# A change to a kernel

A Trainium2 kernel in raw Bass. Each change is traced through the code before it is run; then its result is given, and at the end why.

## The inputs

From the reference program:

~~~python
D_MODEL = 1024
BATCH = 1
SEQ = 512
DEPTH = 2
GRID_W = 64
CTX_LEN = 256
D_MIX = D_MODEL
D_FOURIER = D_MIX // 2
FOURIER_GROUPS = 8
FOURIER_GW = D_FOURIER // FOURIER_GROUPS
D_MLSTM = D_MIX - D_FOURIER
MLSTM_HEADS = 4
MLSTM_HD = D_MLSTM // MLSTM_HEADS
N_GATE = 4 * MLSTM_HEADS
D_IN = D_FOURIER + 2 * D_MLSTM + N_GATE
CONV_K = 3
CHUNK = 128
D_FF = 2816
N_MOD = 9
FFN_RES = 0.5
EPS = 1e-6
kernel_name = "hybrid_fourier_mlstm_macaron_dit"
_drawn_inputs = setup_inputs
def setup_inputs(seed: int = 0) -> dict:
    key = jax.random.key(seed)
    ks = jax.random.split(key, 20)
    nrm = lambda k, shape, s: jax.random.normal(k, shape, jnp.float32) * s
    forget_bias = jnp.linspace(3.0, 6.0, MLSTM_HEADS, dtype=jnp.float32)
    gb = nrm(ks[14], (DEPTH, 4, MLSTM_HEADS), 0.1)
    gb = gb + jnp.stack([jnp.zeros_like(forget_bias), forget_bias,
                         jnp.zeros_like(forget_bias), forget_bias])[None]
    return {
        "x": nrm(ks[0], (BATCH, SEQ, D_MODEL), 1.0),
        "c": nrm(ks[1], (BATCH, D_MODEL), 1.0),
        "ctx": nrm(ks[2], (BATCH, CTX_LEN, D_MODEL), 1.0),
        "c_ctx": nrm(ks[3], (D_MODEL,), 1.0),
        "w_ada": nrm(ks[4], (DEPTH, D_MODEL, N_MOD * D_MODEL), 0.5 * D_MODEL ** -0.5),
        "b_ada": nrm(ks[5], (DEPTH, N_MOD * D_MODEL), 0.02),
        "norm_w": 1.0 + nrm(ks[6], (DEPTH, 6, D_MODEL), 0.05),
        "w_ff_in": nrm(ks[7], (DEPTH, 2, D_MODEL, 2 * D_FF), D_MODEL ** -0.5),
        "w_ff_out": nrm(ks[8], (DEPTH, 2, D_FF, D_MODEL), D_FF ** -0.5),
        "w_in": nrm(ks[9], (DEPTH, D_MODEL, D_IN), D_MODEL ** -0.5),
        "w_fmix": nrm(ks[10], (DEPTH, FOURIER_GROUPS, FOURIER_GW, FOURIER_GW), FOURIER_GW ** -0.5),
        "conv_w": nrm(ks[11], (DEPTH, CONV_K, CONV_K, D_MLSTM), (CONV_K * CONV_K) ** -0.5),
        "conv_b": nrm(ks[12], (DEPTH, D_MLSTM), 0.02),
        "w_qkv": nrm(ks[13], (DEPTH, 3, MLSTM_HEADS, MLSTM_HD, MLSTM_HD), MLSTM_HD ** -0.5),
        "gate_b": gb,
        "mlstm_norm_w": 1.0 + nrm(ks[15], (DEPTH, D_MLSTM), 0.05),
        "w_out": nrm(ks[16], (DEPTH, D_MIX, D_MODEL), D_MIX ** -0.5),
    }
def setup_inputs(seed=0):
    import zlib
    import numpy as np
    out = dict(_drawn_inputs(seed))
    spreads = {}
    factors = {'conv_b': 3.072, 'mlstm_norm_w': 4.469}
    for name, (base, spread) in spreads.items():
        noise = np.random.default_rng([zlib.crc32(name.encode()), seed]).standard_normal(out[name].shape)
        drawn = base * np.exp(spread * noise) if base else spread * noise
        out[name] = __import__('jax').numpy.asarray(drawn.astype(out[name].dtype))
    for name, factor in factors.items():
        out[name] = (out[name] * factor).astype(out[name].dtype)
    return out
~~~

## The kernel

This version passes the check below. Parts that the changes do not touch are left out, as marked.

~~~python
from contextlib import ExitStack, contextmanager
import numpy as np
import concourse.bass as bass
from concourse import mybir
F32 = mybir.dt.float32
F32R = mybir.dt.float32r
BF16 = mybir.dt.bfloat16
ALU = mybir.AluOpType
ACT = mybir.ActivationFunctionType
AX_X = mybir.AxisListType.X
P = 128
D = 1024
KC = D // P
# ... lines 14 to 20 left out
GW = 384
GT = GW // P
SLOT = 2048
HB = 512
# ... lines 25 to 29 left out
HG = FC * GW
A_H = XN
A_YS = A_H + 8 * GW
# ... lines 33 to 38 left out
A_CONV = A_H + HG + 8 * GW
# ... lines 40 to 113 left out
def build(nc, x_in, w_ada0, w_ada_t, c_row_in, norm_w, w_ff_in, w_ff_out, w_in, w_gates, w_out, w_qkv, cvec_in, gate_b_in,
          b_col_in, nw_col_in, convw_in, convb_in, hn_w_in, fmix_in, dft_l_in, dft_c_in, dft_g_in, tri_in, out):
    ctx = ExitStack()
    with ctx:
# ... lines 118 to 125 left out
        hj_hi = [sb(f"hj_hi{i}", [P, GW], F32R) for i in range(4)]
        hj_lo = [sb(f"hj_lo{i}", [P, GW], F32R) for i in range(4)]
# ... lines 128 to 130 left out
        acc = sb("acc", [P, 2, HB])
# ... lines 132 to 135 left out
        ident = sb("ident", [P, P])
# ... lines 137 to 144 left out
        m_scale = sb("m_scale", [P, KC, 2])
        m_shift = sb("m_shift", [P, KC, 2])
# ... lines 147 to 152 left out
        ps = ctx.enter_context(nc.psum_tensor("ps", [P, 8, 512], F32))
# ... lines 154 to 173 left out
        def in_parts(sub, groups):
            if not sub["final"]:
                return [(2 * g, 0, g * GW, GW) for g in groups]
# ... lines 177 to 179 left out
        def gate_out(sub, f, part):
            b, col, _, wd = part
# ... lines 182 to 195 left out
        xab = at(A_XAB, NT * P).rearrange("p (t n) -> p t n", t=NT)
        place = {"gate": A_GATE, "head": A_HEAD}
        def small(n, which="gate", end=A_DFTG):
            place[which] += n
            assert place[which] <= end
            return at(place[which] - n, n)
        ab = at(A_GATE, 256)
        g16 = small(NT * 16)
        g_abs = small(48).rearrange("p (a h) -> p a h", h=4)
        lfs = small(64).rearrange("p (d k h) -> p d k h", d=2, k=8)
        igs = small(64).rearrange("p (d k h) -> p d k h", d=2, k=8)
        b_tok = small(64)
        r_tok = small(64)
        r_row = small(P)
        cm_row = small(P)
        m_row = small(P)
        nm_row = small(P)
        d_row = small(P)
        rw_row = small(P)
        p0 = small(6 * 64)
        rmax0, btot0, m0, mprev0, mlast0, dec0 = (p0[0:1, 64 * i:64 * i + 64] for i in range(6))
        cols = small(4)
        dec = small(64)
        em_arg = small(64)
        wi, em, wst = (small(48).rearrange("p (d t h) -> p d t h", d=2, t=NT) for _ in range(3))
        def head(n):
            return small(n, "head", XN)
        qT, kT = head(TOK), head(TOK)
        ktok = head(TOK).rearrange("p (t n) -> p t n", t=NT)
        vtok = head(NT * HV).rearrange("p (t n) -> p t n", t=NT)
        wv = head(NT * HV).rearrange("p (t n) -> p t n", t=NT)
        wt = head(TOK).rearrange("p (t n) -> p t n", t=NT)
        cst = head(NT * HV).rearrange("p (k n) -> p k n", k=NT)
        num = wv
        bn = small(NT * 6).rearrange("p (t n) -> p t n", t=NT)
        mv = small(NT * 2).rearrange("p (t n) -> p t n", t=NT)
        den = small(4 * NT).rearrange("p (a t) -> p a t", a=4)
        def hsum(h):
# ... lines 234 to 240 stand in the diff
            "y_sq y_done std1 x_new std2 rs2 xs xT modded xn_hi xn_done "
            "gated gate_in dft_in rows_sb rows_mm out_dma dve act_ms act_ms2 "
            "win_evac mix_const g_cp g_tok g_abs g_exp g_ln g_lf g_b g_r g_rT g_rmx g_rr g_m g_dec g_bc g_rows g_T g_arg g_w "
            "ab_mm ab_sb fold folded xab_mm xab_sb f_mm f_sb conv conv_silu "
            "qkv_mm qkv_sb st_mm mb_mm wt_sb wv_sb cloc_mm cst_sb p_sb io_mm comb hvar hstd hn hnT mix_done"
        ).split():
            S[name] = ctx.enter_context(nc.semaphore("s_" + name))
        S["ada_first"] = [ctx.enter_context(nc.semaphore(f"s_ada_first{i}")) for i in range(4)]
        S["ada0_raw"] = [ctx.enter_context(nc.semaphore(f"s_ada0_raw{i}")) for i in range(8)]
        N_SLOTS = SUBS[-1]["slot"] + SUBS[-1]["in_slots"] + SUBS[-1]["k_slots"]
        block = ctx.enter_context(nc.Block())
        def in_steps(sub, loop, per):
            n0 = sub["slot"]
            done = LEAD
            for l, h0, count in sub["ada_in"]:
                with loop(count, per[0]) as i:
                    for s in range(2):
                        yield (i * 2 + (done + s), i * 2 + (n0 + done + s), i * 2 + (done + s), s, (l, i, h0, l * HALVES + h0),
                               (0, 1))
                done += 2 * count
            if done < FC:
                with loop((FC - done) // 2, per[1]) as i:
                    for s in range(2):
                        yield i * 2 + (done + s), i * 2 + (n0 + done + s), i * 2 + (done + s), s, None, (0, 1)
            for k in range(FC, FC + LEAD):
                half = None
                if sub["ada_tail"]:
                    l, h0 = sub["ada_tail"]
                    half = (l, 0, h0, l * HALVES + h0)
                yield k, n0 + k, k - FC, k % 2, half, (1,)
        def out_steps(sub, g, loop, per):
            k = sub["k_slots"]
            n0 = sub["slot"] + sub["in_slots"] + g * k
            s = 0
            if g == 0:
                if sub["ada_out"]:
                    l, h = sub["ada_out"]
                    for i in range(2):
                        for u in range(4):
                            yield i * 4 + u, n0 + i * 4 + u, i * 4 + u, (l, h + i, l * HALVES + h + i), u, None
                    s = 8
                else:
                    for s in range(2):
                        yield s, n0 + s, s, None, None, None
                    s = 2
            while g == 1 and s < min(norm_stages(sub, 0), k):
                yield s, n0 + s, s, None, None, s
                s += 1
            pairs = (k - 1 - s) // 2
            if pairs > 1:
                with loop(pairs, per) as i:
                    for u in range(2):
                        yield i * 2 + (s + u), i * 2 + (n0 + s + u), s + u, None, None, None
                s += 2 * pairs
            while s < k:
                yield s, n0 + s, s, None, None, None
                s += 1
        def psum_tile(i):
            return ps[:, 2 * i:2 * i + 2, :].rearrange("p b n -> p (b n)")
        def norm_work(sub, g, s):
            n = sub["groups"][g]
            a, b, t, c = s, s - 1, s - 2, s - 3
            lo = c if g == 0 else s - 4
            if sub["kind"] == "ffn" and g == 0 and not sub["final"]:
                t = t // 2 if t % 2 == 0 else -1
                c = lo = c // 2 if c % 2 == 0 else -1
            if sub["kind"] == "mix" and g == 0:
                b, t, c, lo = s, s - 1, s - 1, s - 1
            if sub["final"]:
                b = t = c = lo = -1
            return [i if 0 <= i < n else None for i in (a, b, t, c, lo)]
        def norm_stages(sub, g):
            if sub["kind"] == "ffn" and g == 0 and not sub["final"]:
                return 2 * sub["groups"][g] + 2
            if sub["kind"] == "mix" and g == 0:
                return sub["groups"][g] + 1
# ... lines 317 to 322 stand in the diff
            m, n0 = sub["mix"], sub["slot"]
            outs = tiles_of(sub)
            n_out = sum(sub["groups"])
            ctx_out = n_out == NT
            def evac(ch):
                n = n0 + ch // 2 + (1 if ch >= 4 else 0)
                act.wait_ge(S["w_used"], 2 * n + ch % 2 + 1 + START)
                for g in range(2):
                    w = GW if ch < 4 else sub["groups"][g] * P
                    dst = xmT[:, ch, g * GW:g * GW + w] if ch < 4 else mixT[:, g, ch - 4, 0:w]
                    b = ch % 3
                    src = ps[:, b + 3 * g, 0:w] if ch < 4 or ctx_out else ps[:, b, g * GW:g * GW + w]
                    ins = nc.scalar.activation(dst, src, ACT.Sigmoid if ch >= 8 else ACT.Copy)
                ins.then_inc(S["win_evac"], 1)
            def conv_silu(h):
                act.wait_ge(S["conv"], 4 * m + h + 1)
                nc.scalar.activation(convT[:, h, :], convT[:, h, :], ACT.Silu).then_inc(S["conv_silu"], 1)
            def split(s):
                split_w(n0 + s, (n0 + s) % 2, KC * 16 if s == 2 else SLOT)
            evac(0)
            evac(1)
            split(2)
            evac(2)
            evac(3)
            split(3)
            conv_silu(0)
            split(4)
            evac(4)
            act.wait_ge(S["g_abs"], m + 1)
            nc.scalar.activation(g_abs, g_abs, ACT.Exp, scale=-1.0).then_inc(S["g_exp"], 1)
            act.wait_ge(S["g_exp"], m + 1)
            nc.scalar.activation(g_abs, g_abs, ACT.Ln, bias=ones[:, 0:1]).then_inc(S["g_ln"], 1)
            conv_silu(1)
            evac(5)
            split(5)
            evac(6)
            conv_silu(2)
            evac(7)
            split(6)
# ... lines 362 to 379 left out
            def take(dst, src, scale, signal):
                nc.scalar.activation(dst, src, ACT.Copy, scale=scale).then_inc(S[signal], 1)
            def project(h, a):
                dst, b0 = ((qT, 0), (kT, 2), (ktok, 4), (vtok, 0))[a]
                act.wait_ge(S["qkv_mm"], 4 * (4 * m + h) + a + 1)
                for g in range(2):
                    w = (len(outs[g]) if a == 0 else GT) * P
                    src = ps[:, b0 + g, 0:w]
                    if a < 2:
                        to = dst[:, g * GW:g * GW + w]
# ... lines 390 to 392 left out
                    ins = nc.scalar.activation(to, src, ACT.Copy, scale=float(HD) ** -0.5 if a in (1, 2) else 1.0)
                ins.then_inc(S["qkv_sb"], 1)
            def weights(h, d):
# ... lines 396 to 399 left out
                for t in outs[0] + outs[1]:
                    col = scan_col(d, scan_k(d, t), h)
                    ins = nc.scalar.activation(wt[:, t, :], ps[:, 2 + t // GT, (t % GT) * P:(t % GT + 1) * P], ACT.Exp,
                                               bias=r_tok[:, col:col + 1])
                ins.then_inc(S["wt_sb"], 1)
            for h in range(HEADS):
# ... lines 406 to 418 left out
                nc.scalar.activation(mixT[:, 0, h, :], ps[:, 7, 0:GW], ACT.Copy)
                ins = nc.scalar.activation(mixT[:, 1, h, 0:P], ps[:, 7, GW:512], ACT.Copy)
                if ctx_out:
                    ins = nc.scalar.activation(mixT[:, 1, h, P:GW], ps[:, 6, 0:CTX], ACT.Copy)
# ... lines 423 to 426 left out
                nc.scalar.activation(den[:, 0, 0:n_out], mv[:, 0:n_out, 1], ACT.Sqrt, bias=eps[:, 0:1]).then_inc(S["hstd"], 1)
        def mixer_dve(dve, own, sub, split_w, first_out):
# ... lines 429 to 431 left out
            link = own.link
            g5 = g16.rearrange("p (t d b h) -> p t d b h", t=NT, d=2, b=2)
            v8 = lambda a: a.rearrange("p (d c) -> p d c", d=2)
            def split(s):
                split_w(n0 + s, (n0 + s) % 2, KC * 16 if s == 2 else SLOT)
# ... lines 437 to 455 left out
            def gates_copy():
                dve.wait_ge(S["w_used"], 2 * (n0 + 3) + START)
                nc.vector.tensor_copy(acc[0:16, :, 0:GW], ps[0:16, 6:8, 0:GW]).then_inc(S["g_cp"], 1)
# ... lines 459 to 557 left out
            def combine(h, d):
                md = 2 * (4 * m + h) + d
                dve.wait_ge(S["io_mm"], md + 1)
                for g in range(2):
# ... lines 562 to 567 left out
                    if g == 0:
                        own.mark(ins)
# ... lines 570 to 612 left out
        def head_out(pe, sub, h):
# ... lines 614 to 617 left out
            for t in range(n_out):
                ins = nc.tensor.transpose(ps[:, 6 + t // GT, (t % GT) * P:(t % GT + 1) * P], hsum(h)[:, t, :], ident[:])
            ins.then_inc(S["hnT"], 1)
        def mixer_pe(pe, sub, turn_late, banks_free):
# ... lines 622 to 626 left out
            def chunk(ch, groups):
# ... lines 628 to 634 left out
                for k in range(KC):
                    for i, (w, xx) in enumerate(((hi, xn_hi), (hi, xn_lo), (lo, xn_hi))):
                        for g in groups:
                            wd = GW if ch < 4 or ctx_out else SEQ
                            ins = mm(ps[:, ch % 3 + 3 * g, 0:wd], w[:, k, c * P:(c + 1) * P], xx[:, k, g * GW:g * GW + wd],
# ... lines 640 to 658 left out
            for k in range(KC):
                for i, (xx, w) in enumerate(((xn_hi, hi), (xn_lo, hi), (xn_hi, lo))):
                    for g in range(2):
                        ins = mm(ps[0:16, 6 + g, 0:GW], w[:, k, :], xx[:, k, g * GW:(g + 1) * GW],
# ... lines 663 to 666 left out
            for t in range(NT):
                ins = nc.tensor.transpose(ps[:, 7, t * 16:t * 16 + 16], acc[0:16, t // GT, (t % GT) * P:(t % GT + 1) * P], ident[0:16, 0:16])
# ... lines 669 to 677 left out
            nc.tensor.transpose(ps[0:64, 7, 224:352], r_tok, ident[:]).then_inc(S["g_rT"], 1)
            chunk(7, out_groups)
            pe.wait_ge(S["g_rmx"], m + 1)
            mm(ps[0:1, 7, 352:416], cols[0:64, 2:3], ident[0:64, 0:64], start=True, stop=True).then_inc(S["g_rr"], 1)
# ... lines 682 to 688 left out
            for i, row in enumerate((m_row, d_row, rw_row)):
                ins = nc.tensor.transpose(ps[:, 7, 64 * i:64 * i + 64], row[0:64], ident[0:64, 0:64])
# ... lines 691 to 693 left out
            def project(h, a):
                for g in range(2):
                    if a < 2:
                        w = (len(outs[g]) if a == 0 else GT) * P
                        ins = mm(ps[:, 2 * a + g, 0:w], qkv_w[:, a, h, :], convT[:, h, g * GW:g * GW + w], start=True, stop=True)
# ... lines 699 to 704 left out
            def maxima(h, d):
                for g in range(2):
                    nt = len(outs[g])
                    mm(ps[:, 2 + g, 0:nt * P], ident_bf[:], mask[:, d, :].unsqueeze(1).to_broadcast([P, nt, P]), start=True, stop=False)
                    for i, t in enumerate(outs[g]):
                        col = scan_col(d, scan_k(d, t), h)
                        ins = mm(ps[:, 2 + g, i * P:(i + 1) * P], ident[0:64, col:col + 1].to_broadcast([64, P]), nm_row[0:64],
# ... lines 712 to 787 left out
        def _(sp):
# ... lines 789 to 794 left out
            def unit(count, l, h, u):
                sp.wait_ge(S["ada_used"], 2 * count + START)
                src = w_ada_t[l].rearrange("(h u) p k -> u p h k", u=4)[u, :, bass.ds(h, 1), :].rearrange("p h k -> p (h k)")
                sp.dma_start(acc[:].rearrange("p a n -> p (a n)"), src).then_inc(S["ada_raw"], 16)
# ... lines 799 to 804 left out
            def load_x(tiles, name):
                for t in tiles:
                    sp.dma_start(x[:, t, :], x_in[t]).then_inc(S[name], 16)
            sp.dma_start(cvec[:], cvec_in).then_inc(S["c_in"], 16)
            first_half(0)
            for dst, src in ((b_col[:], b_col_in), (nw_col[:], nw_col_in)):
                sp.dma_start(dst, src).then_inc(S["early_consts"], 16)
# ... lines 812 to 814 left out
            load_x(range(GT), "x_in")
            first_units(3, range(4))
            load(0, 0, w_ff_in[0, 0, 0])
            load_x(range(GT, NT), "x_late")
            load(1, 1, w_ff_in[0, 0, 1])
            for dst, src in ((convw[:], convw_in), (convb[:], convb_in), (hn_w[:], hn_w_in), (tri, tri_in), (gate_b[:], gate_b_in)):
                sp.dma_start(dst, src).then_inc(S["consts"], 16)
# ... lines 822 to 867 left out
        def _(pool):
            nc.gpsimd.memset(ones[:], 1.0)
            nc.gpsimd.memset(eps[:], EPS)
            nc.gpsimd.memset(ident[:], 0.0).then_inc(S["pool_consts"], 1)
            pool.wait_ge(S["pool_consts"], 1)
            nc.gpsimd.affine_select(out=ident[:], in_=ident[:], compare_op=ALU.not_equal, fill=1.0, base=0,
                                    pattern=[[-1, P]], channel_multiplier=1).then_inc(S["pool_consts"], 1)
            steps = Count(pool, S["fold"])
            def fold(sub, h):
# ... lines 877 to 883 left out
                steps.mark(nc.gpsimd.tensor_tensor(fold_tmp[:, P:n - 1], low[:, P + 1:n], low[:, GW - 1:n:-1], ALU.add))
                steps.wait()
                nc.gpsimd.tensor_tensor(lat, low[:, P:0:-1], lat, ALU.subtract)
                steps.mark(nc.gpsimd.tensor_tensor(low[:, n + 1:GW], low[:, n - 1:P:-1], low[:, n + 1:GW], ALU.subtract))
                steps.wait()
                ins = nc.gpsimd.tensor_copy(low[:, 1:n], fold_tmp[:, 0:n - 1])
                if sum(sub["groups"]) == NT:
                    cx, c2 = mixT[:, 1, h, P:GW], fold_tmp[:, n:n + P - 1]
# ... lines 892 to 898 left out
                pool.sem_inc(S["folded"], 1)
            pool.wait_ge(S["x_in"], 16 * GT)
            pool.wait_ge(S["x_late"], 16 * (NT - GT))
# ... lines 902 to 910 left out
        def _(act):
            loop = plain_loop(act)
            def split_w(n, par, width=SLOT):
                if isinstance(n, int) and n >= N_SLOTS:
                    return
                act.wait_ge(S[f"w_raw{par}"], n * 8 + (16 - 8 * par))
                if not isinstance(n, int) or n >= 2:
                    act.wait_ge(S["w_used"], n * 2 - 2 + START)
                nc.scalar.activation(w_hi[par][:, 0:width], raw[par][:, 0:width], ACT.Copy).then_inc(S["w_hi"], 1)
# ... lines 920 to 930 left out
            def stage(sub, g, s):
# ... lines 932 to 935 left out
                if c is not None:
                    prenorm_split(x0 + c, tiles[c], turn_bank(sub["next"], c) if g else 6)
# ... lines 938 to 943 left out
            def prenorm_stat(xi, t, i):
                nc.scalar.activation(dummy, x[:, t, :], ACT.Square, scale=1.0 / 32,
                                     accum_out=stat[:, i, 3:4]).then_inc(S["act_ms2"], 1)
                act.wait_ge(S["act_ms2"], xi + 1)
                nc.scalar.activation(stat[:, i, 4:5], stat[:, i, 3:4], ACT.Sqrt, bias=eps[:, 0:1]).then_inc(S["std2"], 1)
            def prenorm_scale(xi, t, i):
                act.wait_ge(S["rs2"], xi + 1)
                nc.scalar.activation(ys(i), x[:, t, :], ACT.Copy, scale=stat[:, i, 5:6]).then_inc(S["xs"], 1)
            def prenorm_split(xi, t, b):
                act.wait_ge(S["modded"], xi + 1)
                nc.scalar.activation(xn_hi[:, :, t * P:(t + 1) * P], ps[:, b:b + 2, :].rearrange("p b (c w) -> p (b c) w", w=P),
                                     ACT.Copy).then_inc(S["xn_hi"], 1)
            def mean_square(yi, i, src):
                nc.scalar.activation(dummy, src, ACT.Square, scale=1.0 / 32, accum_out=stat[:, i, 0:1]).then_inc(S["y_sq"], 1)
                act.wait_ge(S["y_sq"], yi + 1)
                nc.scalar.activation(stat[:, i, 1:2], stat[:, i, 0:1], ACT.Sqrt, bias=eps[:, 0:1]).then_inc(S["std1"], 1)
            def evacuate(sub, g):
                n_end = sub["slot"] + sub["in_slots"] + (g + 1) * sub["k_slots"]
                for i in range(sub["groups"][g]):
                    if i < sub["groups"][g] - 1:
                        act.wait_ge(S["y_done"], sub["y_done"] + g * (GT - 1) + i + 1)
                    else:
                        act.wait_ge(S["w_used"], 2 * n_end + START)
                    mean_square(sub["y"] + g * GT + i, i, psum_tile(i))
            def load_constants(sub):
                l, j = sub["l"], sub["j"]
                if sub["y"]:
                    act.wait_ge(S["x_new"], sub["y"])
                nw = norm_w[l, 2 * j + 1:2 * j + 2, :]
                for s in range(2):
                    act.dma_start(gate_row[:, s, :], nw.to_broadcast([P, D])).then_inc(S["gate_in"], 16)
                if sub["kind"] == "mix":
                    act.wait_ge(S["xn_done"], sub["xn"])
                    act.dma_start(qkv_w, w_qkv[l].rearrange("a h d e -> d a h e")).then_inc(S["mix_const"], 16)
                    for dst, src in ((fmix_w, fmix_in[l]), (dft_g, dft_g_in), (tri, tri_in)):
                        act.dma_start(dst, src).then_inc(S["mix_const"], 16)
            def first_out(sub):
                nb = sub["slot"] + sub["in_slots"]
                for c in range(2):
                    hj(sub, 0, c, 2 * nb + c, nb % 2 * 2 + c)
            act.dma_start(silu_row[:], c_row_in.to_broadcast([P, 2, D])).then_inc(S["c_row"], 16)
            act.wait_ge(S["c_in"], 16)
            nc.scalar.activation(silu_c[:], cvec[:], ACT.Silu).then_inc(S["silu_c"], 1)
            act.wait_ge(S["c_row"], 16)
            nc.scalar.activation(silu_row[:], silu_row[:], ACT.Silu).then_inc(S["silu_row"], 1)
            act.wait_ge(S["pool_consts"], 2)
            for t in range(GT):
                act.wait_ge(S["x_in"], 16 * GT)
                prenorm_stat(t, t, t)
# ... lines 993 to 1003 stand in the diff
                act.wait_ge(S["w_used"], n * 2 + 2 + START)
                for part in in_parts(sub, groups):
                    b, col, _, wd = part
                    ins = nc.scalar.activation(gate_out(sub, f, part), ps[:, s * 4 + b, col:col + wd], ACT.Silu)
                ins.then_inc(S["silu"], 1)
            def lead(prev, sub):
                n0, late = sub["slot"], sub["late"]
                par0, x0 = n0 % 2, sub["xn"] - late
                tiles = tiles_of(prev)[1] if prev else list(range(GT, NT))
                def stat_(i):
                    if prev and i < late:
                        act.wait_ge(S["x_new"], sub["y"] - late + i + 1)
                        prenorm_stat(x0 + i, tiles[i], i)
                def scale_(i):
                    if prev and i < late:
                        prenorm_scale(x0 + i, tiles[i], i)
                def split_(i):
                    if i < late:
                        prenorm_split(x0 + i, tiles[i], turn_bank((sub["l"], sub["j"]), i))
                if prev:
                    evacuate(prev, 1)
                split_w(n0 + 1, 1 - par0)
                stat_(0)
                stat_(1)
                scale_(0)
                scale_(1)
                gate_silu(sub, 0, n0, 0, 0, (0,))
                stat_(2)
                scale_(2)
                load_constants(sub)
                split_w(n0 + 2, par0)
                split_(0)
                split_(1)
                gate_silu(sub, 1, n0 + 1, 1, 1, (0,))
                split_w(n0 + 3, 1 - par0)
                split_(2)
                gate_silu(sub, 2, n0 + 2, 2, 0, (0,))
                split_w(n0 + 4, par0)
                gate_silu(sub, 3, n0 + 3, 3, 1, (0,))
            prev = None
            for sub in SUBS:
                l, j, n0 = sub["l"], sub["j"], sub["slot"]
                par0 = n0 % 2
                if sub["kind"] == "ffn":
                    lead(prev, sub)
                    for k, n, f, s, half, groups in in_steps(sub, loop, (0, 0)):
                        split_w(n + 1, (par0 + s + 1) % 2)
# ... lines 1051 to 1053 left out
                else:
                    load_constants(sub)
                    mixer_act(act, sub, split_w, first_out)
                for g in range(len(sub["groups"])):
# ... lines 1058 to 1065 left out
                    for s, n, par, half, u, st in out_steps(sub, g, loop, 0):
# ... lines 1067 to 1070 left out
                        split_w(n + 1, ahead)
# ... lines 1072 to 1083 left out
                if sub["next"][1] == 1:
                    evacuate(sub, 1)
                    split_w(n0 + sub["in_slots"] + 2 * sub["k_slots"] + 1, (par0 + sub["in_slots"] + 1) % 2)
# ... lines 1087 to 1089 left out
        def _(dve):
            own = Count(dve, S["dve"])
            dve.sem_inc(S["w_lo"], START)
            dve.sem_inc(S["ada_used"], START)
            def split_w(n, par, width=SLOT):
                if isinstance(n, int) and n >= N_SLOTS:
                    return
                dve.wait_ge(S["w_hi"], n + 1)
                if not isinstance(n, int) or n >= 2:
                    dve.wait_ge(S["w_used"], n * 2 - 2 + START)
                nc.vector.tensor_tensor(w_lo[par][:, 0:width], raw[par][:, 0:width], w_hi[par][:, 0:width].bitcast(F32),
                                        ALU.subtract).then_inc(S["w_lo"], 1)
# ... lines 1102 to 1107 left out
            def unit(half, count, u, n_streams):
                if u == 0:
                    dve.wait_ge(S["fin_read"], half)
                dve.wait_ge(S["ada_raw"], count * 16 + 16)
                for s in range(n_streams):
                    dve.wait_ge(S["ada_used"], count * 2 + (s + START))
                    ins = nc.vector.scalar_tensor_tensor(out=junk[:], in0=acc[:].rearrange("p a n -> p (a n)"), scalar=1.0,
# ... lines 1115 to 1117 left out
            def add_bias(h, hl, src):
                bias = b_col[:, bass.ds(h * 4, 4)].unsqueeze(2).to_broadcast([P, 4, 2])
                dst = vecs[:, bass.ds(hl, 1), :, :].rearrange("p a c s -> p (a c) s")
                nc.vector.tensor_tensor(dst, src, bias, ALU.add).then_inc(S["fin_read"], 1)
# ... lines 1122 to 1124 left out
            def finish_col(h, hl, bank_):
                dve.wait_ge(S["fin_mm"], h + 1)
                add_bias(h, hl, ps[:, bank_, GW:GW + 8].rearrange("p (c s) -> p c s", s=2))
# ... lines 1128 to 1135 left out
            def make_mod(l, j):
                h = 6 * j
                dve.wait_ge(S["fin_read"], l * HALVES + h + 4)
                nc.vector.tensor_copy(m_shift[:], vecs[:, h:h + 2].rearrange("p a c s -> p (a c) s"))
                own.link(nc.vector.scalar_tensor_tensor(
                    out=m_scale[:], in0=vecs[:, h + 2:h + 4].rearrange("p a c s -> p (a c) s"), scalar=1.0,
# ... lines 1142 to 1145 left out
            def prenorm_mod(xi, t, b):
                s = 0 if t < NTL else 1
                tile = ps[:, b:b + 2, :].rearrange("p b (c w) -> p (b c) w", w=P)
                dve.wait_ge(S["xT"], xi + 1)
                own.link(nc.vector.tensor_tensor(tile, tile, m_scale[:, :, s].unsqueeze(2).to_broadcast([P, KC, P]), ALU.mult))
                nc.vector.tensor_tensor(tile, tile, m_shift[:, :, s].unsqueeze(2).to_broadcast([P, KC, P]),
                                        ALU.add).then_inc(S["modded"], 1)
            def prenorm_lo(xi, t, b):
                tile = ps[:, b:b + 2, :].rearrange("p b (c w) -> p (b c) w", w=P)
                dve.wait_ge(S["xn_hi"], xi + 1)
                nc.vector.tensor_tensor(xn_lo[:, :, t * P:(t + 1) * P], tile, xn_hi[:, :, t * P:(t + 1) * P].bitcast(F32),
                                        ALU.subtract).then_inc(S["xn_done"], 1)
            def residual(sub, g, i):
                dve.wait_ge(S["std1"], sub["y"] + g * GT + i + 1)
                own.link(nc.vector.reciprocal(stat[:, i, 2:3], stat[:, i, 1:2]))
                nc.vector.scalar_tensor_tensor(out=ys(i), in0=psum_tile(i), scalar=stat[:, i, 2:3],
                                               in1=gate_row[:, 0 if tiles_of(sub)[g][i] < NTL else 1, :],
                                               op0=ALU.mult, op1=ALU.mult).then_inc(S["gated"], 1)
            def stage(sub, g, s):
                tiles, y0, x0 = tiles_of(sub)[g], sub["y"] + g * GT, sub["xn"] + g * GT
                a, b, _, c, lo = norm_work(sub, g, s)
                if c is not None and b == a:
                    prenorm_mod(x0 + c, tiles[c], turn_bank(sub["next"], c) if g else 6)
                if b is not None:
                    prenorm_rs(x0 + b, b)
                if c is not None and b != a:
                    prenorm_mod(x0 + c, tiles[c], turn_bank(sub["next"], c) if g else 6)
                if lo is not None:
                    prenorm_lo(x0 + lo, tiles[lo], turn_bank(sub["next"], lo) if g else 6)
            def evacuate(sub, g):
                if sub["y"] + g * GT:
                    dve.wait_ge(S["x_new"], sub["y"] + g * GT)
                for i in range(sub["groups"][g]):
                    residual(sub, g, i)
            def first_out(sub):
                nb = sub["slot"] + sub["in_slots"]
                for c in range(2):
                    hj(sub, 0, c, sub["hj"] + c, 2 * nb + c, nb % 2 * 2 + c)
            def first_units(i, units):
                for u in units:
                    dve.wait_ge(S["ada0_raw"][4 * (i - 2) + u], 16)
                    for s in range(2):
                        done = 8 * (i - 2) + 2 * u + s
                        if done:
                            dve.wait_ge(S["ada0_used"], done)
                        nc.vector.scalar_tensor_tensor(out=junk[:], in0=ada0_t(i)[:, u, :], scalar=1.0, in1=silu_row[:, s, :], op0=ALU.mult,
                                                       op1=ALU.mult, accum_out=ada_col[:, u, s:s + 1]).then_inc(S["ada0_used"], 1)
            def first_rows(i):
                dve.wait_ge(S["rows_mm"], i + 1)
                nc.vector.tensor_copy(acc[0:2, i % 2, :], ps[0:2, 5 - i, :]).then_inc(S["rows_sb"], 1)
            dve.wait_ge(S["silu_row"], 1)
            first_units(2, range(2))
# ... lines 1198 to 1222 stand in the diff
            dve.wait_ge(S["pool_consts"], 2)
            nc.vector.tensor_copy(ident_bf[:], ident[:])
            nc.vector.tensor_scalar(mask[:], tri, -1.0, -NEG, ALU.add, ALU.mult).then_inc(S["dve_consts"], 1)
            def gate_mul(sub, k, f, s, groups):
                dve.wait_ge(S["silu"], k + (sub["proj"] + 1))
                for part in in_parts(sub, groups):
                    b, col, _, wd = part
                    hd = gate_out(sub, f, part)
                    ins = nc.vector.tensor_tensor(hd, hd, ps[:, s * 4 + b + 1, col:col + wd], ALU.mult)
                ins.then_inc(S["h_done"], 1)
            def lead(prev, sub):
                n0, late = sub["slot"], sub["late"]
                par0, x0 = n0 % 2, sub["xn"] - late
                tiles = tiles_of(prev)[1] if prev else list(range(GT, NT))
                def rs_(i):
                    if prev and i < late:
                        prenorm_rs(x0 + i, i)
                def mod_(i):
                    if i < late:
                        prenorm_mod(x0 + i, tiles[i], turn_bank((sub["l"], sub["j"]), i))
                def lo_(i):
                    if i < late:
                        prenorm_lo(x0 + i, tiles[i], turn_bank((sub["l"], sub["j"]), i))
                if prev:
                    evacuate(prev, 1)
                split_w(n0 + 1, 1 - par0)
                rs_(0)
                rs_(1)
                mod_(0)
                rs_(2)
                mod_(1)
                gate_mul(sub, 0, 0, 0, (0,))
                split_w(n0 + 2, par0)
                lo_(0)
                lo_(1)
                gate_mul(sub, 1, 1, 1, (0,))
                mod_(2)
                split_w(n0 + 3, 1 - par0)
                lo_(2)
                gate_mul(sub, 2, 2, 0, (0,))
                split_w(n0 + 4, par0)
                gate_mul(sub, 3, 3, 1, (0,))
            prev = None
            for sub in SUBS:
                l, j, n0 = sub["l"], sub["j"], sub["slot"]
                par0 = n0 % 2
                if sub["kind"] == "ffn":
# ... lines 1270 to 1273 left out
                    for k, n, f, s, half, groups in in_steps(sub, own.loop, (0, 0)):
                        split_w(n + 1, (par0 + s + 1) % 2)
# ... lines 1276 to 1285 left out
                else:
                    mixer_dve(dve, own, sub, split_w, first_out)
                if sub["next"]:
                    make_mod(*sub["next"])
                for g in range(len(sub["groups"])):
# ... lines 1291 to 1299 left out
                    for s, n, par, half, u, st in out_steps(sub, g, own.loop, 0):
# ... lines 1301 to 1304 left out
                        split_w(n + 1, ahead)
# ... lines 1306 to 1323 left out
                if sub["next"][1] == 1:
                    evacuate(sub, 1)
                    split_w(n0 + sub["in_slots"] + 2 * sub["k_slots"] + 1, (par0 + sub["in_slots"] + 1) % 2)
# ... lines 1327 to 1329 left out
        def _(pe):
            loop = plain_loop(pe)
            mm = nc.tensor.matmul
            pe.sem_inc(S["w_used"], START)
            def project_in(sub, n, par, b, groups=(0, 1)):
# ... lines 1335 to 1337 left out
                for c in range(2):
                    for k in range(KC):
                        for i, (w, xx) in enumerate(((hi, xn_hi), (hi, xn_lo), (lo, xn_hi))):
                            for part, col, t0, wd in in_parts(sub, groups):
                                ins = mm(ps[:, 4 * b + part + c, col:col + wd], w[:, k, c, :], xx[:, k, t0:t0 + wd],
                                         start=(k == 0 and i == 0), stop=(k == KC - 1 and i == 2))
                ins.then_inc(S["w_used"], 2)
            def project_out(sub, g, s, n, par, q0, first, last):
# ... lines 1346 to 1348 left out
                pe.wait_ge(S["w_lo"], n + 1 + START)
                def part(i, c):
                    for a, (xx, w) in enumerate(((halves[c][0], hi), (halves[c][0], lo), (halves[c][1], hi))):
                        for hf in range(2):
                            ins = mm(ps[:, 2 * i + hf, :], xx[:, i * P:(i + 1) * P], w[:, c, hf * 512:(hf + 1) * 512],
                                     start=first and c == 0 and a == 0, stop=last and c == 1 and a == 2,
                                     skip_group_check=True)
                    return ins
                n_tiles = sub["groups"][g]
                if last or (first and g == 1):
                    pe.wait_ge(S["hj_lo"], s * 2 + (q0 + 2))
                    for i in range(n_tiles):
                        if g == 1 and first:
                            pe.wait_ge(S["gated"], sub["y"] + i + 1)
                        for c in range(2):
                            ins = part(i, c)
                            if i == n_tiles - 1:
                                ins.then_inc(S["w_used"], 1)
                        if last and i < n_tiles - 1:
                            ins.then_inc(S["y_done"], 1)
                    return
                for c in range(2):
                    pe.wait_ge(S["hj_lo"], s * 2 + (q0 + c + 1))
                    for i in range(n_tiles):
                        ins = part(i, c)
                    ins.then_inc(S["w_used"], 1)
            def gate_half(sub, i, b0):
                h = 6 * sub["j"] + 4 + i
                pe.wait_ge(S["fin_read"], sub["l"] * HALVES + h + 1)
                if sub["gate"] or i:
                    pe.wait_ge(S["row_read"], 2 * sub["gate"] + (i if b0 == 6 and not sub["final"] else 0))
                for s in range(2):
                    for c in range(4):
                        ins = mm(ps[:, b0 + s, c * P:(c + 1) * P], vecs[:, h, c, s:s + 1].to_broadcast([P, P]), ident[:],
                                 start=True, stop=True)
                ins.then_inc(S["row_mm"], 1)
            def turn(xi, i, rows, b=6, before=0):
                pe.wait_ge(S["xs"], xi + 1)
                if xi > before:
# ... lines 1388 to 1395 stand in the diff
            pe.wait_ge(S["pool_consts"], 2)
            pe.wait_ge(S["silu_c"], 1)
            for i in range(2):
                pe.wait_ge(S["ada_first"][i], 16)
                for k in range(KC):
                    ins = mm(ps[0:2, 5 - i, :], silu_c[:, k, :], ada0(i)[:, k, :], start=(k == 0), stop=(k == KC - 1))
                ins.then_inc(S["rows_mm"], 1)
            for i in range(2):
                pe.wait_ge(S["rows_sb"], i + 1)
# ... lines 1405 to 1411 stand in the diff
                     turn_bank((sub["l"], sub["j"]), i), min(i, 1))
            def banks_free(sub, k):
                if sub["y"]:
                    pe.wait_ge(S["gated"], sub["y"] - sub["late"] + min(k, sub["late"]))
            def lead(sub):
                n0, late, p0 = sub["slot"], sub["late"], sub["proj"]
                par0 = n0 % 2
                pe.wait_ge(S["xn_done"], sub["xn"] - late)
                banks_free(sub, 1)
                project_in(sub, n0, par0, 0, (0,))
                turn_late(sub, 0)
                if late > 1:
                    banks_free(sub, 2)
                    turn_late(sub, 1)
                banks_free(sub, late)
                project_in(sub, n0 + 1, 1 - par0, 1, (0,))
                if late > 2:
                    turn_late(sub, 2)
                pe.wait_ge(S["h_done"], p0 + 1)
                project_in(sub, n0 + 2, par0, 0, (0,))
                pe.wait_ge(S["h_done"], p0 + 2)
# ... lines 1433 to 1439 stand in the diff
                if sub["kind"] == "ffn":
                    lead(sub)
                    if sub["final"]:
                        gate_half(sub, 0, 2)
                        gate_half(sub, 1, 6)
                    for k, n, f, s, half, groups in in_steps(sub, loop, (0, 0)):
                        pe.wait_ge(S["h_done"], k + (sub["proj"] - 1))
                        project_in(sub, n, (par0 + s) % 2, s, groups)
                    pe.wait_ge(S["h_done"], sub["proj"] + sub["in_slots"] - (0 if sub["final"] else 1))
                else:
                    mixer_pe(pe, sub, turn_late, banks_free)
                for g in range(len(sub["groups"])):
                    nb = n0 + sub["in_slots"] + g * sub["k_slots"]
                    q0 = sub["hj"] + g * 2 * sub["k_slots"]
                    pb = nb % 2
                    done = 0
                    for s, n, par, half, u, st in out_steps(sub, g, loop, 0):
                        dyn = not isinstance(s, int)
                        project_out(sub, g, s, n, (pb + par) % 2, q0,
                                    first=(not dyn and s == 0), last=(not dyn and s == sub["k_slots"] - 1))
                        if sub["kind"] == "mix" and g == 0 and s == 0:
                            head_out(pe, sub, HEADS - 1)
                            pe.wait_ge(S["mix_done"], HEADS * (sub["mix"] + 1))
                        if not sub["final"] and g == 0 and not dyn and s < 2:
                            if sub["kind"] == "ffn":
                                pe.wait_ge(S["h_done"], sub["proj"] + sub["in_slots"])
                            gate_half(sub, s, 6)
                        if st is not None and not sub["final"]:
                            t = norm_work(sub, 0, st)[2]
                            if t is not None:
                                turn(sub["xn"] + t, t, 2 * sub["gate"] + 2)
                            done = st + 1
                for s in range(done, norm_stages(sub, 0)):
                    t = norm_work(sub, 0, s)[2]
                    if t is not None:
                        turn(sub["xn"] + t, t, 2 * sub["gate"] + 2)
def kernel(x, c, ctx, c_ctx, w_ada, b_ada, norm_w, w_ff_in, w_ff_out, w_in, w_fmix, conv_w, conv_b, w_qkv, gate_b,
           mlstm_norm_w, w_out):
    import concourse.bacc as bacc
# ... lines 1479 to 1497 left out
    arrays = {
        "x_in": np.concatenate([np.asarray(x)[0], np.asarray(ctx)[0]]).reshape(NT, P, D),
# ... lines 1500 to 1530 left out
~~~

## The check

Each version is built for the chip and then run in the instruction-level simulator with its race detector on. The run must end, and the outputs must be finite and agree with the reference within bounds. A version can fail by a data race, a semaphore race, a deadlock, NaN or inf, wrong values, a read of memory that it has not written, or a refusal by the build. The simulator fills memory that was never written with NaN and refuses most reads of bytes that still belong to an earlier tile.

## Change 1, to the kernel above

~~~diff
--- before.py
+++ after.py
@@ -234,7 +234,7 @@
             return convT[:, h, :].rearrange("p (t n) -> p t n", t=NT)
         S = {}
         for name in (
-            "c_in x_late early_consts consts pool_consts ada0_used dve_consts x_in "
+            "c_in x_late mod_made mod_act early_consts consts pool_consts ada0_used dve_consts x_in "
             "w_raw0 w_raw1 w_hi w_lo w_used "
             "ada_raw ada_used c_row silu_row fin_mm fin_read row_mm row_read silu_c "
             "silu h_done hj_hi hj_lo "
@@ -317,6 +317,8 @@
             return sub["groups"][g] + 3 + g
         def turn_bank(nxt, i):
             return 6 if i % 2 == 0 else 4 if nxt[1] == 1 else 2
+        def first_bank(i):
+            return (6, 2, 4)[i]
         def plain_loop(eng):
             return lambda trips, per: eng.Fori(0, trips)
         def mixer_act(act, sub, split_w, first_out):
@@ -993,11 +995,20 @@
             for t in range(GT):
                 prenorm_scale(t, t, t)
             split_w(0, 0)
+            act.wait_ge(S["mod_made"], 1)
+            act.wait_ge(S["xT"], GT)
+            for k in range(KC):
+                part = ps[:, first_bank(2) + k // 4, (k % 4) * P:(k % 4 + 1) * P]
+                ins = nc.scalar.activation(part, part, ACT.Identity, scale=m_scale[:, k, 0:1], bias=m_shift[:, k, 0:1])
+            ins.then_inc(S["mod_act"], 1)
+            prenorm_split(0, 0, first_bank(0))
+            prenorm_split(1, 1, first_bank(1))
+            act.wait_ge(S["mod_act"], 1)
+            act.sem_inc(S["modded"], 1)
+            prenorm_split(2, 2, first_bank(2))
             act.wait_ge(S["x_late"], 16 * (NT - GT))
             for t in range(GT, NT):
                 prenorm_stat(t, t, t)
-            for t in range(GT):
-                prenorm_split(t, t, turn_bank((0, 0), t))
             for t in range(GT, NT):
                 prenorm_scale(t, t, t)
             def gate_silu(sub, k, n, f, s, groups):
@@ -1198,25 +1209,25 @@
             first_rows(0)
             first_units(2, range(2, 4))
             dve.wait_ge(S["early_consts"], 16 * 2)
-            finish_col(0, 0, 6)
+            finish_col(0, 0, 0)
             dve.wait_ge(S["ada0_used"], 8)
             add_bias(2, 2, ada_col[:])
             dve.wait_ge(S["fin_read"], 2)
             first_rows(1)
-            finish_col(1, 1, 6)
+            finish_col(1, 1, 0)
             for t in range(GT):
                 prenorm_rs(t, t)
             first_units(3, range(4))
             dve.wait_ge(S["ada0_used"], 16)
             add_bias(3, 3, ada_col[:])
             make_mod(0, 0)
-            for i in range(GT + 1):
-                if i < GT:
-                    prenorm_mod(i, i, turn_bank((0, 0), i))
-                if i == 1:
-                    split_w(0, 0)
-                if i > 0:
-                    prenorm_lo(i - 1, i - 1, turn_bank((0, 0), i - 1))
+            dve.wait_ge(S["dve"], own.n)
+            dve.sem_inc(S["mod_made"], 1)
+            for i in range(2):
+                prenorm_mod(i, i, first_bank(i))
+            split_w(0, 0)
+            for i in range(GT):
+                prenorm_lo(i, i, first_bank(i))
             for t in range(GT, NT):
                 prenorm_rs(t, t)
             dve.wait_ge(S["consts"], 16 * 5)
@@ -1388,8 +1399,6 @@
                     pe.wait_ge(S["xn_done"], xi - before)
                 if rows:
                     pe.wait_ge(S["row_read"], rows)
-                else:
-                    pe.wait_ge(S["fin_read"], 4)
                 for c in range(KC):
                     ins = nc.tensor.transpose(ps[:, b + c // 4, (c % 4) * P:(c % 4 + 1) * P], ys(i)[:, c * P:(c + 1) * P], ident[:])
                 ins.then_inc(S["xT"], 1)
@@ -1405,7 +1414,7 @@
                 if i:
                     pe.wait_ge(S["fin_read"], 1)
                 for c in range(4):
-                    ins = nc.tensor.transpose(ps[:, 6, GW + 2 * c:GW + 2 * c + 2], acc[0:2, i % 2, c * P:(c + 1) * P], ident[0:2, 0:2])
+                    ins = nc.tensor.transpose(ps[:, 0, GW + 2 * c:GW + 2 * c + 2], acc[0:2, i % 2, c * P:(c + 1) * P], ident[0:2, 0:2])
                 ins.then_inc(S["fin_mm"], 1)
             def turn_late(sub, i):
                 turn(sub["xn"] - sub["late"] + i, i if sub["y"] else GT + i, 2 * sub["gate"],
@@ -1433,7 +1442,7 @@
                 project_in(sub, n0 + 3, 1 - par0, 1, (0,))
                 pe.wait_ge(S["xn_done"], sub["xn"])
             for t in range(GT):
-                turn(t, t, 0, turn_bank((0, 0), t), min(t, 1))
+                turn(t, t, 0, first_bank(t), t)
             for sub in SUBS:
                 n0 = sub["slot"]
                 par0 = n0 % 2
~~~

### Trace

1. The hunks in order.
 - Names: adds semaphores `mod_made` and `mod_act`.
 - `first_bank(i)`: 6, 2, 4 for i = 0, 1, 2.
 - ACT prologue: waits `mod_made` and `xT`, modulates tile 2 in place in banks 4-5, and moves the three splits ahead of the late stats. It increments `mod_act`, and also `modded` by one.
 - DVE prologue: `finish_col` reads bank 0 instead of 6. DVE signals `mod_made`, modulates tiles 0 and 1 only, then does the weight split and three `prenorm_lo`.
 - PE `turn`: the `fin_read >= 4` wait goes.
 - PE column transposes go to bank 0.
 - PE first turns use `first_bank(t)` with `before=t`.

2. Names. The printed lists plus the two extra groups come to a little over 100 semaphores, against the 256 on the core, of which some are reserved. Both new names are looked up under the same spelling, and `first_bank` is in `build`'s scope before the engine blocks. This closes.

3. Column path on bank 0. PE forms rows in bank 5 (i=0) and bank 4 (i=1), incrementing `rows_mm`. DVE `first_rows(i)` copies `ps[0:2, 5 - i, :]` to `acc` and increments `rows_sb`. PE waits `rows_sb >= i+1`, and for i=1 also `fin_read >= 1`, then writes four 2-column transposes at `ps[:, 0, GW + 2*c...]` and increments `fin_mm`. `finish_col(0, 0, 0)` waits `fin_mm >= 1` and reads `ps[:, 0, 384:392]`; `add_bias` raises `fin_read` to 1. Writer and reader name the same bank and columns. The i=1 transposes cannot start before the first read has completed, so bank 0 has no collision there.

4. Could the first projection overwrite bank 0 under `finish_col(1, 1, 0)`? `lead` begins with `pe.wait_ge(S["xn_done"], sub["xn"] - late)`, which is 3 for the first sub if its late tiles are 3 to 5, as `list(range(GT, NT))` gives. `xn_done` comes from `prenorm_lo`, after `make_mod`, whose wait is `fin_read >= 0*HALVES + 0 + 4`. The four increments are finish 0, bias 2, finish 1, bias 3. The read has therefore completed before PE writes bank 0 again.

5. The removed wait in `turn`. It held the first turns off bank 6 until the column reads there were over. Those reads now sit in bank 0. Does any turn still need it? Turn 0 writes banks 6-7 and turn 1 banks 2-3, with no earlier user in the printed prologue. Turn 2 writes banks 4-5, which DVE read in `first_rows`; PE has passed `rows_sb >= 2` by then. With `before=t`, `xi > before` is false for all three, so no `xn_done` is awaited, and none is needed for disjoint bank pairs. The source `ys(i)` is still guarded by `xs >= xi+1`.

6. Late turns of the first sub also had `rows` = 0 if `gate` is 0. For xi=3 (bank 6) `before` is 0: wait `xn_done >= 3`. For xi=4 (bank 2) `before` is 1: wait >= 3. For xi=5 (bank 6) the wait is >= 4, which frees tile 3. All imply `fin_read` 4. `project_in` on half b=1 writes banks 4-5, where tile 2 was; its last reader `prenorm_lo(2)` gave the third `xn_done`, already awaited. These reuse orders hold.

7. `mod_made`. `make_mod` writes `m_shift` by an unmarked copy, then `m_scale` through `own.link`. The left-out lines after it have room for little beyond the operands and `prenorm_rs`; the printed uses treat `link` as a counted dependency. `dve.wait_ge(S["dve"], own.n)` then waits for the last counted DVE instruction, after which `dve.sem_inc` fires. A bare semaphore op on the sequencer is not by itself a completion signal; here a wait for the counted instruction precedes it. The `m_shift` copy precedes the counted one on the strict FIFO that the Trainium skill's PSUM page gives VectorE, whose pipe empties before the next op starts. The body of `Count` is left out, so the attribute `n` cannot be checked there.

8. ACT modulation of tile 2. After `mod_made >= 1` and `xT >= 3`, eight activations treat `ps[:, 4 + k//4, (k%4)*128 ...]`: k=0 is bank 4 column 0, k=3 bank 4 column 384, k=7 bank 5 column 384. That matches the transposes' layout. `Identity` computes scale*x+bias with [P,1] operands; column 0 of the last dim is right because tile 2 is below `NTL` = 4. The write is fp32 to PSUM, legal for ScalarE. DVE meanwhile touches banks 6-7 and 2-3, and PE is held at `xn_done >= 3`. No collision follows.

9. Does `modded`, incremented by two engines, race? DVE gives 1 and 2. ACT's `prenorm_split(0)` waits >= 1 and split 1 waits >= 2; only then come `act.wait_ge(S["mod_act"], 1)` and `act.sem_inc(S["modded"], 1)`, making 3. Split 2 waits >= 3, and the `mod_act` wait also covers its read of ACT's own output. The fourth increment is DVE's on tile 3: it needs `xT >= 4`, which needs `xn_done >= 3`, which needs `xn_hi >= 3`, which follows split 2. Each increment that a wait does not count is ordered after that wait or after the increments it counts.

10. Overlap of readers. `prenorm_lo(i)` waits `xn_hi >= i+1`, so DVE reads a pair only after ACT has left it. DVE's mod of tile 1 in banks 2-3 may run beside ACT's split 0 in 6-7: different banks. The next `make_mod` rewrites `m_scale` after DVE has passed `xn_hi >= 3`, hence after ACT's reads.

11. Cycles? ACT at `mod_made` has already done the stats for tiles 0 to 2, their scales and `split_w(0, 0)`. DVE before `mod_made` needs `silu_row`, `rows_mm`, `std2`, `fin_mm`, DMA data and its own counts, all available. PE's three turns need only `xs` 1 to 3. DVE's `split_w(0, 0)` needs `w_hi >= 1`, issued by ACT earlier. `prenorm_lo(2)` needs ACT's split 2, which needs nothing further from DVE. ACT then runs late stats, giving `std2` 4 to 6; DVE `prenorm_rs(3..5)` answers with `rs2`, and ACT's late scales follow. The chain ends.

12. Moved late stats write `dummy`, now after the splits. Its placement is left out, but later `lead` calls run stats and `mean_square` while `xn_hi` is live for the other group, so the printed use is already of that kind. The `xs` order remains 0 to 5.

13. Weighing: no certain fault was found. The riskiest new access is ACT's in-place work on banks 4-5 with DVE-made scale and shift, closed by `act.wait_ge(S["mod_made"], 1)` and `act.wait_ge(S["xT"], GT)`. The forecast is a pass, with residual doubt on the unseen `Count` and SP lines.

Verdict before the run: it passes the check (chance of passing: 85 in 100).

### Result

The version passed the check. It also gave the right result on a Trainium2 chip.

## Why change 1 passed

A near version deadlocked:

~~~text
DeadlockException: Deadlock detected!
simulate(): machine quiescent with 33 timeline(s) still parked — deadlock:
  core 0 I-1020: parked on SemWait { wait: SyncWait { sync_type: semaphore, id: 135, ant_name: Some("s_modded"), wait_mode: sem_ge_imm, wait_value: Some(3), wait_reg: None }, receive_overhead_ns: 8 }
  core 0 I-3347: parked on SemWait { wait: SyncWait { sync_type: semaphore, id: 136, ant_name: Some("s_xn_hi"), wait_mode: sem_ge_imm, wait_value: Some(3), wait_reg: None }, receive_overhead_ns: 7 }
[cut]
~~~

From that version to this one:

~~~diff
--- before.py
+++ after.py
@@ -235,5 +235,5 @@
         S = {}
         for name in (
-            "c_in x_late mod_made early_consts consts pool_consts ada0_used dve_consts x_in "
+            "c_in x_late mod_made mod_act early_consts consts pool_consts ada0_used dve_consts x_in "
             "w_raw0 w_raw1 w_hi w_lo w_used "
             "ada_raw ada_used c_row silu_row fin_mm fin_read row_mm row_read silu_c "
@@ -1001,6 +1001,9 @@
                 part = ps[:, first_bank(2) + k // 4, (k % 4) * P:(k % 4 + 1) * P]
                 ins = nc.scalar.activation(part, part, ACT.Identity, scale=m_scale[:, k, 0:1], bias=m_shift[:, k, 0:1])
+            ins.then_inc(S["mod_act"], 1)
             prenorm_split(0, 0, first_bank(0))
             prenorm_split(1, 1, first_bank(1))
+            act.wait_ge(S["mod_act"], 1)
+            act.sem_inc(S["modded"], 1)
             prenorm_split(2, 2, first_bank(2))
             act.wait_ge(S["x_late"], 16 * (NT - GT))
~~~

The easiest place to break was the count on `modded`. DVE now modulates only two first tiles, `for i in range(2): prenorm_mod(i, i, first_bank(i))`, so it raises `modded` to 2. ACT still calls `prenorm_split(2, 2, first_bank(2))`, which waits `xi + 1` = 3. The third count comes from `act.sem_inc(S["modded"], 1)`. It follows splits 0 and 1, so it cannot meet their waits, and `act.wait_ge(S["mod_act"], 1)` puts it after the last in-place activation on banks 4-5. That wait also orders split 2 after ACT's own write.

The near version lacked `mod_act` and that increment. Its message names both ends: one instruction parked on `s_modded` at 3 (likely ACT's split 2), one on `s_xn_hi` at 3 (likely DVE's `prenorm_lo(2)`). DVE's next `modded` increment, for a late tile, stands behind that `prenorm_lo`, and PE's late turn needs three `xn_done`. The queues therefore wait in a ring.

In the kernel before the change, `prenorm_mod` for all `GT` = 3 tiles on DVE supplied the third count. The deciding rule, a count per awaited tile from an instruction ahead of the wait, comes from the code. The message confirms it.

The trace in hindsight. Step 9 decided it: DVE gives 1 and 2, ACT the third after `mod_act`. Step 11 then finds no ring. One false ground: step 7's "whose pipe empties before the next op starts". The Trainium skill's VectorE page calls that drain "**not** a data-visibility fence" and says an op that is not held starts earlier. The drain therefore does not prove that the uncounted `m_shift` copy has landed; the wait for the counted instruction behind it on the same strict FIFO does. Step 7 also rests on the left-out `Count` and end of `make_mod`, and step 12 on the left-out placement of `dummy` and on earlier use; the pass settles those doubts for this version. Step 2's total recounts to 94 + 4 + 8 = 106.

To carry over. When part of a per-tile loop moves to another engine, recount each semaphore the loop raised. Check that the missing count does not stand behind the first wait needing it, and that it lands only after the moved work has completed.
